# A change to a kernel

A Trainium2 kernel in Tile for eight cores. Each change is traced through the code before it is run; then its result is given, and at the end why.

## The inputs

From the reference program:

~~~python
D_MODEL = 1024
BATCH = 1
SEQ = 512
DEPTH = 2
GRID_W = 64
CTX_LEN = 256
N_MIXERS = 2
N_HEADS = 16
N_KV_HEADS = 4
HEAD_DIM = 64
GROUP = N_HEADS // N_KV_HEADS
Q_WIDTH = N_HEADS * HEAD_DIM
KV_WIDTH = N_KV_HEADS * HEAD_DIM
WINDOW = 128
BLOCK = 128
SPAN = BLOCK + 2 * WINDOW
ROPE_BASE = 10000.0
AXIS_DIM = HEAD_DIM // 2
FOURIER_GROUPS = 4
FOURIER_GROUP_CH = D_MODEL // FOURIER_GROUPS
D_FF = 2816
N_MOD = 9
LN_EPS = 1e-5
ALPHA = (2.0 * DEPTH) ** 0.25
BETA = (8.0 * DEPTH) ** -0.25
NEG_INF = -1e30
N_ATTN_LAYERS = (DEPTH + N_MIXERS - 1) // N_MIXERS
N_FOURIER_LAYERS = (DEPTH + N_MIXERS - 2) // N_MIXERS
kernel_name = "hybrid_window_sink_gqa_fnet_macaron_deepnorm"
_drawn_inputs = setup_float32
def setup_float32(seed: int = 0) -> dict:
    key = jax.random.key(0)
    ks = jax.random.split(key, 16)
    def nrm(k, shape, s):
        return jax.random.normal(k, shape, jnp.float32) * s
    qkv_w = Q_WIDTH + 2 * KV_WIDTH
    return {
        "x": nrm(ks[0], (BATCH, SEQ, D_MODEL), 1.0),
        "c": nrm(ks[1], (BATCH, D_MODEL), 1.0),
        "ctx": nrm(ks[2], (BATCH, CTX_LEN, D_MODEL), 1.0),
        "c_ctx": nrm(ks[3], (D_MODEL,), 1.0),
        "mod_w": nrm(ks[4], (DEPTH, D_MODEL, N_MOD * D_MODEL), D_MODEL ** -0.5),
        "mod_b": nrm(ks[5], (DEPTH, N_MOD * D_MODEL), 0.02),
        "ln_g": 1.0 + nrm(ks[6], (DEPTH, 3, D_MODEL), 0.02),
        "ln_b": nrm(ks[7], (DEPTH, 3, D_MODEL), 0.02),
        "ffn_wi": nrm(ks[8], (DEPTH, 2, D_MODEL, 2 * D_FF), D_MODEL ** -0.5),
        "ffn_wo": nrm(ks[9], (DEPTH, 2, D_FF, D_MODEL), BETA * D_FF ** -0.5),
        "attn_wqkv": nrm(ks[10], (N_ATTN_LAYERS, D_MODEL, qkv_w), D_MODEL ** -0.5),
        "attn_bqkv": nrm(ks[11], (N_ATTN_LAYERS, qkv_w), 0.02),
        "attn_wo": nrm(ks[12], (N_ATTN_LAYERS, Q_WIDTH, D_MODEL), BETA * Q_WIDTH ** -0.5),
        "attn_sink": nrm(ks[13], (N_ATTN_LAYERS, N_HEADS), 1.0),
        "fourier_wo": nrm(ks[14], (N_FOURIER_LAYERS, D_MODEL, D_MODEL), BETA * D_MODEL ** -0.5),
    }
def setup_float32(seed=0):
    import zlib
    import numpy as np
    out = dict(_drawn_inputs(seed))
    spreads = {}
    factors = {'mod_b': 4.112, 'attn_bqkv': 8.0, 'attn_sink': 8.0}
    for name, (base, spread) in spreads.items():
        noise = np.random.default_rng([zlib.crc32(name.encode()), seed]).standard_normal(out[name].shape)
        drawn = base * np.exp(spread * noise) if base else spread * noise
        out[name] = __import__('jax').numpy.asarray(drawn.astype(out[name].dtype))
    for name, factor in factors.items():
        out[name] = (out[name] * factor).astype(out[name].dtype)
    return out
def setup_inputs():
    return {k: jnp.asarray(v).astype(jnp.bfloat16) for k, v in setup_float32(0).items()}
~~~

## The kernel

This version passes the check below. Parts that the changes do not touch are left out, as marked.

~~~python
import math
import ml_dtypes
import numpy as np
import concourse.bass as bass
import concourse.tile as tile
from concourse import mybir
BF = mybir.dt.bfloat16
F32 = mybir.dt.float32
I32 = mybir.dt.int32
ACT = mybir.ActivationFunctionType
ALU = mybir.AluOpType
AX = mybir.AxisListType
# ... lines 13 to 15 left out
ALPHA = 4.0 ** 0.25
EPS = 1e-5
NEG = -1e30
FJ = [(0, 128), (128, 128), (256, 96)]
# ... lines 20 to 28 left out
def _tables():
    bf = ml_dtypes.bfloat16
    ident = np.eye(128, dtype=np.float32)
    row, col = np.arange(128)[:, None], np.arange(128)[None, :]
# ... lines 33 to 44 left out
    small = np.concatenate([ident, upper, lower] + sels, axis=1).astype(bf)
# ... lines 46 to 63 left out
    return small, rope, csg, csl
def kernel(tc, ins, outs):
    nc = tc.nc
    out = outs[0]
    small_np, rope_np, csg_np, csl_np = _tables()
    small_d = nc.inline_tensor(small_np, name="tab_small")
# ... lines 70 to 76 stand in the diff
        for _ in range(n):
            if not pending:
                return
            for d in pending.pop(0)():
                tc.add_manual_dep(
                    d.ins, inst.ins.name,
                    mybir.DependencyInfo(mybir.DependencyClass.Sync, mybir.DependencyReason.DATA),
                    reason="spread the loads",
                )
    with (
        tc.sbuf_pool(name="const", bufs=1) as cp,
        tc.sbuf_pool(name="wts", bufs=2) as wp,
        tc.sbuf_pool(name="work", bufs=2) as wk,
# ... lines 90 to 111 stand in the diff
        ):
            sems = list(col.sems)
            def exchange(dst, src, **kw):
                sem = sems.pop(0)
# ... lines 116 to 124 stand in the diff
            m_lo = small[:, 256:384]
# ... lines 126 to 134 stand in the diff
                so = ins["ffn_wo"][l, i]
                def wi(t, off, c0, c1):
                    if k not in wi_t:
                        wi_t[k] = (wp.tile([128, 8, 352], BF, name="wa"), wp.tile([128, 8, 352], BF, name="wg"))
                    return [nc.sync.dma_start(out=wi_t[k][t][:, c0:c1, :],
                                              in_=si[:, c0:c1, bass.ds(pid * 352 + off, 352)])]
                def wo(j0, j1):
                    if k not in wo_t:
                        wo_t[k] = wp.tile([128, 3, 1024], BF, name="wo")
                    w = wo_t[k]
                    if j0 == 2:
# ... lines 146 to 152 stand in the diff
                return [nc.sync.dma_start(out=modw[:, c0:c1], in_=ins["mod_w"][l, :, c0:c1])]
            wqkv = cp.tile([128, 8, 256], BF, name="wqkv")
            wsrc = ins["attn_wqkv"][0].rearrange("(c p) f -> p c f", p=128)
            bqkv = cp.tile([128, 2], BF, name="bqkv")
            sink_b = cp.tile([128, 2], BF, name="sink_b")
            rope = cp.tile([128, 512], BF, name="rope")
            awo = cp.tile([128, 1024], BF, name="awo")
            csg = cp.tile([128, 2, 256], BF, name="csg")
            fwo = cp.tile([128, 1024], BF, name="fwo")
            ab = ins["attn_bqkv"][0]
            csl_box = []
            def load_csl(i):
                if not csl_box:
                    csl_box.append(cp.tile([128, 2, 4, 512], BF, name="csl", tag="x_raw"))
# ... lines 167 to 192 left out
            nc.scalar.activation(sc[:], cc[:], ACT.Silu)
            vecs = cp.tile([128, 3, 96], F32, name="vecs")
            def vec_T(i, rows):
                ps = misc_bank([128, 128], BF)
                nc.tensor.transpose(ps[:, 0:rows], vec_raw[0:rows, i, :], ident[0:rows, 0:rows])
                nc.vector.tensor_copy(vecs[:, i, 0:rows], ps[:, 0:rows])
            modv = [cp.tile([128, 72, 2], F32, name="modv0"), cp.tile([128, 72, 1], F32, name="modv1")]
            def mods_send(l, k0, k1, rx, nv):
                nk = k1 - k0
                ps = misc_bank([128, nk * nv])
                for k in range(nk):
# ... lines 204 to 211 stand in the diff
                red = wk.tile([128, nk * nv], F32, name="mod_red")
                nc.vector.tensor_reduce(red[:], rx[:].rearrange("p r f -> p f r"), axis=AX.X, op=ALU.add)
                nc.vector.tensor_tensor(dst, red[:].rearrange("p (k v) -> p k v", v=nv),
                                        vecs[:, l, k0:k1].unsqueeze(2).to_broadcast([128, nk, nv]), op=ALU.add)
# ... lines 216 to 222 stand in the diff
                for b in (b0, b0 + 1):
                    ps = mm_bank([128, 8, 128], BF)
                    for c in range(8):
                        nc.tensor.transpose(ps[:, c, :], x_raw[:, b, c * 128:(c + 1) * 128], ident)
                    if b % 2:
                        nc.vector.tensor_copy(xT[:, :, b, :], ps[:])
                    else:
                        nc.scalar.copy(xT[:, :, b, :], ps[:])
                for b in (b0, b0 + 1):
                    nc.vector.tensor_scalar(XA[:, :, b, :], xT[:, :, b, bass.ds(pidv * 16, 16)], ALPHA, None, op0=ALU.mult)
            def mod_x(b0, v, eng):
                for c, e in enumerate(eng):
                    o = xT[:, c, b0:b0 + 2, :]
                    if e == "A":
                        nc.scalar.activation(o, o, ACT.Identity, bias=modv[0][:, c, v:v + 1], scale=sc1[:, c, v:v + 1])
# ... lines 238 to 353 stand in the diff
            def lnrow(kind, l, i):
# ... lines 355 to 369 stand in the diff
                return t[:]
# ... lines 371 to 393 stand in the diff
            for k, l, i in ((1, 0, 1), (2, 1, 0)):
                for ls in load_ffn(k, l, i):
                    pending += ls
                if k == 2:
                    pending += [load_fourier, lambda: load_csl(0), lambda: load_csl(1)]
            for ls in load_ffn(3, 1, 1):
                pending += ls
# ... lines 401 to 428 stand in the diff
            qT = cp.tile([65, 4, 2, 128], BF, name="qT")
            kT = cp.tile([65, 6, 128], BF, name="kT")
# ... lines 431 to 438 stand in the diff
            oT = cp.tile([128, 4, 128], BF, name="oT")
            def qkv(b0, nb):
                n, T = nb * 16, nb * 128
                rhs = ag_rhs(b0)
                evs = {}
                for which in ((1, 0) if b0 < 4 else (1,)):
                    ps = mm_bank([128, T])
                    for c in range(8):
                        nc.tensor.matmul(ps[:], wqkv[:, c, which * 128:(which + 1) * 128], rhs(c), start=c == 0, stop=c == 7)
                    ev = wk.tile([128, nb, 8, 16], BF, name=f"qkv_ev{which}", tag=f"qkv_ev{which}")
# ... lines 449 to 451 left out
                for which in evs:
                    ev = evs[which]
                    evf = ev[:].rearrange("p b r t -> p (b r t)")
                    for h in ((0, 1) if which == 0 else (0,)):
# ... lines 456 to 460 left out
                        else:
                            rt = wk.tile([128, T], BF, name="rt", tag="rt")
                            nc.vector.tensor_tensor(rt[:], pr[:], rope[:, b0 * 128:b0 * 128 + T], op=ALU.mult)
                            nc.vector.tensor_tensor(dst, rt[0:64, :].rearrange("p (b t) -> p b t", b=nb),
                                                    rt[64:128, :].rearrange("p (b t) -> p b t", b=nb), op=ALU.add)
                    if which == 1:
                        pv = mm_bank([128, nb, 64], BF)
                        for b in range(nb):
                            nc.tensor.transpose(pv[:, b, :], ev[64:128, b].rearrange("p r t -> p (r t)"), ident[64:128, 64:128])
                        nc.scalar.copy(vt[:, b0:b0 + nb, 0:64], pv[:])
# ... lines 471 to 489 stand in the diff
                negm = negms[b]
                pm = misc_bank([65, 2, 128])
                for h in range(2):
                    nc.tensor.matmul(pm[:, h, :], negm[:, h, :], ident, start=True, stop=True)
                nc.scalar.copy(qT[64:65, b], pm[64:65])
                es = wk.tile([128, 2], F32, name="es")
                nc.vector.tensor_tensor(es[:], negm[:, :, 64], sink_b[:], op=ALU.add)
                qa = qT[:, b]
                PT = wk.tile([128, 5, 2, 128], BF, name="PT")
                for i0 in range(0, len(keys), 2):
# ... lines 500 to 512 left out
            def weigh(b):
                PT, es = probs.pop(b)
                keys = keys_of(b)
# ... lines 516 to 523 left out
                for h in range(2):
                    nc.vector.tensor_scalar(on[:, h, :], po[:, h, 0:64], den[:, h:h + 1], None, op0=ALU.mult)
                probs[b] = on
            def turn(b):
                on = probs.pop(b)
                pt = misc_bank([128, 128], BF)
                nc.tensor.transpose(pt[:], on[:].rearrange("p h d -> p (h d)"), ident)
                pump(nc.vector.tensor_copy(oT[:, b, :], pt[:]))
            def oT_rhs(b0, nb):
                return oT[:, b0:b0 + nb, :].rearrange("p b (r t) -> p r b t", r=8)
# ... lines 534 to 549 stand in the diff
            exp_scores(1)
            weigh(1)
            exp_scores(2)
            turn(1)
            gate_a = modvec(0, 5)
            proj(awo, oT_rhs(0, 2), 32, gate_a, rs_buf[0])
            scores_max(3)
# ... lines 557 to 586 stand in the diff
            csl = csl_box[0]
            AB = cp.tile([128, 4, 256], BF, name="AB")
            def dft_ch(b0, nb):
                fr = fr_buf[b0].rearrange("p r (c b t) -> p c b r t", c=2, b=nb)
                hc = wk.tile([128, 2, nb, 128], BF, name="hc")
                nc.vector.tensor_copy(hc[:, 0].rearrange("p b (r t) -> p b r t", r=8), fr[:, 0])
                nc.scalar.copy(hc[:, 1].rearrange("p b (r t) -> p b r t", r=8), fr[:, 1])
                for b in range(nb):
                    ps = mm_bank([128, 256])
                    for c in range(2):
                        nc.tensor.matmul(ps[:], hc[:, c, b, :], csg[:, c, :], start=c == 0, stop=c == 1)
                    if b % 2:
                        nc.vector.tensor_copy(AB[:, b0 + b, :], ps[:])
                    else:
# ... lines 601 to 609 stand in the diff
            gate2 = half_gate(1, 2, "g2")
            fT = cp.tile([128, 4, 128], BF, name="fT")
            for half in range(2):
                ps = mm_bank([128, 256])
                for i in range(8):
                    b, t = i // 2, i % 2
                    nc.tensor.matmul(ps[:], AB[:, b, t * 128:(t + 1) * 128], csl[:, t, b, half * 256:(half + 1) * 256],
                                     start=i == 0, stop=i == 7)
                nc.vector.tensor_copy(fT[:, half * 2:half * 2 + 2, :], ps[:].rearrange("p (b t) -> p b t", b=2))
            for half in range(2):
                proj(fwo, fT[:, half * 2:half * 2 + 2, :].rearrange("p b (r t) -> p r b t", r=8), 32, gate,
# ... lines 621 to 632 stand in the diff
                        nc.tensor.transpose(ps[:, c, :], h[:, c, :], ident)
                    o = wk.tile([n, 1024], BF, name="o_row", tag=f"o_row{n}", bufs=1)
                    nc.vector.tensor_copy(o[:, 0:512], ps[:, 0:4, :].rearrange("p c d -> p (c d)"))
                    nc.scalar.copy(o[:, 512:1024], ps[:, 4:8, :].rearrange("p c d -> p (c d)"))
                    fin_t = fin[b0 // 2]
                    exchange(fin_t[0:n], o[:], repeat="R p f -> S p R f")
                    for b in range(nb):
                        nc.sync.dma_start(
                            out=out[0, (b0 + b) * 128:(b0 + b + 1) * 128, :].rearrange("(r t) d -> t r d", r=8),
# ... lines 642 to 648 stand in the diff
~~~

## The check

Each version is built for the chip and then run in the instruction-level simulator with its race detector on. The run must end, and the outputs must be finite and agree with the reference within bounds. A version can fail by a data race, a semaphore race, a deadlock, NaN or inf, wrong values, a read of memory that it has not written, or a refusal by the build. The simulator fills memory that was never written with NaN and refuses most reads of bytes that still belong to an earlier tile. Tile gives a tile its slot at its first write; tiles of one tag take their slots in the order in which the code first writes them, while other ready work may be reordered; a deadlock over slots is found when the kernel is built. The race detector takes semaphore waits and drains, with what follows from them, as order. Queue order serves between TensorE's matmuls and transposes, except in the row-tile case below; on another engine it does not order a compute instruction's write after an earlier compute instruction's read, whatever the distance. It also counts as data races, when nothing orders them, two engines on one PSUM bank and 32-partition quadrant, reads included; two matmuls from different row tiles of one tiling mode into one bank and quadrant; and two Pool instructions in which different Q7 cores both read or both write the same 16 partitions, the cores being counted from each operand's start partition. A wait on an engine's compute instruction covers its earlier compute instructions. Most reads of SBUF or PSUM bytes last written under another tensor's name are refused, padding included.

## Change 1, to the kernel above

~~~diff
--- before.py
+++ after.py
@@ -70,7 +70,6 @@
     rope_d = nc.inline_tensor(rope_np, name="tab_rope")
     csg_d = nc.inline_tensor(csg_np, name="tab_csg")
     csl_d = nc.inline_tensor(csl_np, name="tab_csl")
-    pid = nc.sync.partition_id()
     pidv = nc.vector.partition_id()
     pending = []
     def pump(inst, n=1):
@@ -90,22 +89,21 @@
         tc.psum_pool(name="psum", bufs=1) as pp,
     ):
         def mm_bank(shape, dt=F32):
-            return pp.tile(shape, dt, name="mm", tag="mm", bufs=3)
-        def two_banks(shape, dt=F32):
-            return pp.tile(shape, dt, name="big", tag="big", bufs=2)
+            return pp.tile(shape, dt, name="mm", tag="mm", bufs=7)
         def misc_bank(shape, dt=F32):
             return pp.tile(shape, dt, name="misc", tag="misc", bufs=1)
         chunks = [(0, 2), (2, 2)]
         modw = cp.tile([128, 9216], BF, name="modw")
         fin = [modw[0:32, 0:8192].rearrange("p (r f) -> p r f", r=8), cp.tile([32, 8, 1024], BF, name="fin_1")[:]]
-        mod_rx = [cp.tile([128, 8, w], F32, name=f"mod_rx{i}") for i, w in enumerate((48, 96, 72))]
-        rs_buf = {b0: cp.tile([128, 8, nb * 128], BF, name=f"rs_{b0}")[:] for b0, nb in chunks + [(4, 2)]}
-        ag_buf = {b0: cp.tile([128, 8, nb * 128], BF, name=f"ag_{b0}")[:] for b0, nb in chunks + [(4, 2)]}
+        mod_rx = [cp.tile([128, 8, w], F32, name=f"mod_rx{i}") for i, w in enumerate((32, 16, 96, 72))]
+        rs_buf = {b0: [cp.tile([128, 8, nb * 64], BF, name=f"rs_{b0}_{i}")[:] for i in range(2)] for b0, nb in chunks + [(4, 2)]}
+        ag_buf = {b0: [cp.tile([128, 8, nb * 64], BF, name=f"ag_{b0}_{i}")[:] for i in range(2)] for b0, nb in chunks + [(4, 2)]}
         fr_buf = {b0: cp.tile([128, 8, nb * 32], BF, name=f"fr_{b0}")[:] for b0, nb in chunks}
         shared = fin + [t[:] for t in mod_rx]
-        for d in (rs_buf, ag_buf, fr_buf):
-            shared += list(d.values())
-        n_ex = 3 + 2 * (3 + 5 * len(chunks))
+        for d in (rs_buf, ag_buf):
+            shared += [t for v in d.values() for t in v]
+        shared += list(fr_buf.values())
+        n_ex = 4 + 4 + len(chunks) * (5 * 2 + 4 * 2 + 2)
         with (
             tc.manual_schedule(),
             tc.collective(replica_groups=GROUPS, shared_outs=shared, sems=n_ex) as col,
@@ -116,9 +114,10 @@
                 inc = col.remote_dma_broadcast_einops(dst, src, remote_sem=sem, **kw)
                 col.wait_inc(sem, inc, acquire=[dst])
             cc = cp.tile([128, 2], BF, name="cc")
-            nc.scalar.dma_start(out=modw[:, 0:3072], in_=ins["mod_w"][0, :, 0:3072])
-            nc.scalar.dma_start(out=cc[:, 0:1], in_=ins["c"][0, :].unsqueeze(1))
-            nc.scalar.dma_start(out=cc[:, 1:2], in_=ins["c_ctx"][:].unsqueeze(1))
+            nc.sync.dma_start(out=modw[:, 0:2048], in_=ins["mod_w"][0, :, 0:2048])
+            nc.scalar.preload_act_table(ACT.Silu)
+            nc.sync.dma_start(out=cc[:, 0:1], in_=ins["c"][0, :].unsqueeze(1))
+            nc.sync.dma_start(out=cc[:, 1:2], in_=ins["c_ctx"][:].unsqueeze(1))
             small = cp.tile([128, 640], BF, name="small")
             ident = small[:, 0:128]
             m_up = small[:, 128:256]
@@ -126,9 +125,11 @@
             sel = [small[:, 384:512], small[:, 512:640]]
             x_raw = cp.tile([128, 6, 1024], BF, name="x_raw", tag="x_raw")
             vec_raw = cp.tile([96, 3, 128], BF, name="vec_raw")
+            nc.sync.dma_start(out=small[:, 0:128], in_=small_d[:, 0:128])
+            nc.sync.dma_start(out=x_raw[:, 4, :], in_=ins["ctx"][0, 0:128])
+            nc.sync.dma_start(out=x_raw[:, 5, :], in_=ins["ctx"][0, 128:256])
             nc.sync.dma_start(out=vec_raw[0:72, 0, :], in_=ins["mod_b"][0, :].rearrange("(k p) -> k p", p=128))
-            nc.sync.dma_start(out=small[:, 0:128], in_=small_d[:, 0:128])
-            nc.sync.dma_start(out=x_raw[:, 4:6, :], in_=ins["ctx"][0].rearrange("(b p) d -> p b d", p=128))
+            pid = nc.sync.partition_id()
             wi_t, wo_t = {}, {}
             def load_ffn(k, l, i):
                 si = ins["ffn_wi"][l, i].rearrange("(c p) f -> p c f", p=128)
@@ -146,7 +147,7 @@
                         return [nc.sync.dma_start(out=w[0:96, 2, :], in_=so[256:352, :])]
                     return [nc.sync.dma_start(out=w[:, j0, :], in_=so[j0 * 128:(j0 + 1) * 128, :])]
                 parts = [lambda t=t, off=off, c0=c0: wi(t, off, c0, c0 + 4)
-                         for c0 in (0, 4) for t, off in ((1, 2816), (0, 0))]
+                         for t, off in ((1, 2816), (0, 0)) for c0 in (0, 4)]
                 return parts, [lambda j=j: wo(j, j + 1) for j in range(3)]
             ls_i, ls_o = load_ffn(0, 0, 0)
             def load_mod(l, c0, c1):
@@ -204,8 +205,9 @@
                     nc.tensor.matmul(ps[:, k * nv:(k + 1) * nv], modw[:, (k0 + k) * 128:(k0 + k + 1) * 128],
                                      sc[:, 0:nv], start=True, stop=True)
                 tx = cp.tile([128, nk * nv], F32, name=f"mod_tx{l}_{k0}")
-                nc.vector.tensor_copy(tx[:], ps[:])
+                cpy = nc.vector.tensor_copy(tx[:], ps[:])
                 exchange(rx[:], tx[:], repeat="R p f -> S p R f")
+                return cpy
             def mods_recv(l, k0, k1, rx, nv):
                 nk = k1 - k0
                 dst = modv[l][:, k0:k1, :]
@@ -216,7 +218,7 @@
             def modvec(l, j, v=0):
                 return modv[l][:, j * 8:(j + 1) * 8, v]
             xT = cp.tile([128, 8, 6, 128], BF, name="xT")
-            XA = cp.tile([128, 8, 6, 16], BF, name="XA")
+            XA = cp.tile([128, 8, 6, 16], F32, name="XA")
             sc1 = cp.tile([128, 8, 2], F32, name="sc1")
             g_half = cp.tile([128, 8, 2], F32, name="g_half")
             def prep_x(b0):
@@ -238,116 +240,120 @@
                     else:
                         g = nc.vector if e == "V" else nc.gpsimd
                         g.tensor_scalar(o, o, sc1[:, c, v:v + 1], modv[0][:, c, v:v + 1], op0=ALU.mult, op1=ALU.add)
-            def evac_pair(k, src, ps, c, gate):
-                d0 = src[:, :, c, :]
-                d1 = src[:, :, c + 1, :]
-                i0 = ps[:, 0, :].rearrange("p (s t) -> p s t", s=8)
-                i1 = ps[:, 1, :].rearrange("p (s t) -> p s t", s=8)
-                if k == 1:
-                    nc.scalar.activation(d0, i0, ACT.Identity, scale=gate[:, c:c + 1])
-                    return nc.scalar.activation(d1, i1, ACT.Identity, scale=gate[:, c + 1:c + 2])
-                nc.scalar.activation(d0, i0, ACT.Identity, scale=gate[:, c:c + 1])
-                return nc.vector.tensor_scalar(d1, i1, gate[:, c + 1:c + 2], None, op0=ALU.mult)
+            def evac(c, src, ps, gate):
+                d = src[:, :, c % 4, :]
+                i = ps.rearrange("p (s t) -> p s t", s=8)
+                if c % 2:
+                    return nc.vector.tensor_scalar(d, i, gate[:, c:c + 1], None, op0=ALU.mult)
+                return nc.scalar.activation(d, i, ACT.Identity, scale=gate[:, c:c + 1])
             def run(hooks, p):
                 for f in hooks.get(p, ()):
                     f()
+            def reduce_out(n, gate, rs_dst, matmuls, loads, hooks):
+                T = 8 * n
+                for half in range(2):
+                    src = wk.tile([128, 8, 4, n], BF, name="rs_src", tag=f"rs_src{n}", bufs=3)
+                    for c in range(half * 4, half * 4 + 4):
+                        ps = mm_bank([128, T])
+                        matmuls(ps, c)
+                        last = evac(c, src, ps[:], gate)
+                        run(hooks, f"d{c}")
+                    exchange(rs_dst[half], src[:].rearrange("p s c t -> p s (c t)"), rearrange="R p S f -> S p R f")
+                pump(last, loads)
             def ffn(wid, rhs, n, gate, rs_dst, hooks={}, loads=4):
                 T = 8 * n
                 wa, wg = wi_t[wid]
                 wo = wo_t[wid]
                 hid = wk.tile([128, 3, T], BF, name="hid", tag=f"hid{n}")
                 for j, (f0, m) in enumerate(FJ):
-                    ps = mm_bank([128, 2, T])
-                    for t, w in ((1, wg), (0, wa)):
-                        for c in range(8):
-                            nc.tensor.matmul(ps[0:m, t, :], w[:, c, f0:f0 + m], rhs(c), start=c == 0, stop=c == 7)
+                    pg = mm_bank([128, T])
+                    for c in range(8):
+                        nc.tensor.matmul(pg[0:m, :], wg[:, c, f0:f0 + m], rhs(c), start=c == 0, stop=c == 7)
                     sg = wk.tile([128, T], BF, name="sg", tag=f"sg{n}")
-                    nc.scalar.activation(sg[0:m, :], ps[0:m, 1, :], ACT.Silu)
-                    nc.vector.tensor_tensor(hid[0:m, j, :], ps[0:m, 0, :], sg[0:m, :], op=ALU.mult)
-                    run(hooks, f"u{j}")
-                src = wk.tile([128, 8, 8, n], BF, name="rs_src", tag=f"rs_src{n}")
-                for half in range(2):
-                    ps = two_banks([128, 2, 2, 256])
-                    for cp2 in range(2):
-                        c0 = half * 4 + cp2 * 2
-                        for q in range(2):
-                            c = c0 + q
-                            for j, (f0, m) in enumerate(FJ):
-                                nc.tensor.matmul(ps[:, cp2, q, 0:T], wo[0:m, j, c * 128:(c + 1) * 128], hid[0:m, j, :],
-                                                 start=j == 0, stop=j == 2)
-                        last = evac_pair(cp2 + half * 2, src, ps[:, cp2, :, 0:T], c0, gate)
-                        run(hooks, f"d{half * 2 + cp2}")
-                exchange(rs_dst, src[:].rearrange("p s c t -> p s (c t)"), rearrange="R p S f -> S p R f")
-                pump(last, loads)
-            def proj(wo, rhs_ap, n, gate, rs_dst, loads=2):
-                T = 8 * n
-                src = wk.tile([128, 8, 8, n], BF, name="rs_src", tag=f"rs_src{n}")
-                for cp2 in range(4):
-                    ps = mm_bank([128, 2, T])
-                    for q in range(2):
-                        c = cp2 * 2 + q
-                        nc.tensor.matmul(ps[:, q, :], wo[:, c * 128:(c + 1) * 128], rhs_ap, start=True, stop=True)
-                    last = evac_pair(cp2, src, ps, cp2 * 2, gate)
-                exchange(rs_dst, src[:].rearrange("p s c t -> p s (c t)"), rearrange="R p S f -> S p R f")
-                pump(last, loads)
-            def bc(v, n):
-                return v.unsqueeze(2).to_broadcast([128, 8, n])
+                    nc.scalar.activation(sg[0:m, :], pg[0:m, :], ACT.Silu)
+                    run(hooks, f"g{j}")
+                    pa = mm_bank([128, T])
+                    for c in range(8):
+                        nc.tensor.matmul(pa[0:m, :], wa[:, c, f0:f0 + m], rhs(c), start=c == 0, stop=c == 7)
+                    run(hooks, f"a{j}")
+                    nc.vector.tensor_tensor(hid[0:m, j, :], pa[0:m, :], sg[0:m, :], op=ALU.mult)
+                    run(hooks, f"h{j}")
+                def matmuls(ps, c):
+                    for j, (f0, m) in enumerate(FJ):
+                        nc.tensor.matmul(ps[:], wo[0:m, j, c * 128:(c + 1) * 128], hid[0:m, j, :],
+                                         start=j == 0, stop=j == 2)
+                reduce_out(n, gate, rs_dst, matmuls, loads, hooks)
+            def proj(wo, rhs_ap, n, gate, rs_dst, loads=2, hooks={}):
+                def matmuls(ps, c):
+                    nc.tensor.matmul(ps[:], wo[:, c * 128:(c + 1) * 128], rhs_ap, start=True, stop=True)
+                reduce_out(n, gate, rs_dst, matmuls, loads, hooks)
             def layer_norm(rx, n, xa, prm, h_out, keep=True):
-                W = 8 * n
+                W = 4 * n
                 zz = wk.tile([128, 8, 2, n], BF, name="zz", tag=f"zz{n}")
                 z = zz[:, :, 0, :]
-                box = []
-                def gather():
-                    s1 = wk.tile([128, 4, W], BF, name="s1", tag=f"s1{n}", bufs=1)
-                    nc.vector.tensor_tensor(s1[:], rx[:, 0:4, :], rx[:, 4:8, :], op=ALU.add)
+                box = {}
+                def gather(i):
+                    r = rx[i]
+                    cs = slice(i * 4, i * 4 + 4)
+                    s1 = wk.tile([128, 4, W], BF, name="s1", tag=f"s1{n}")
+                    nc.vector.tensor_tensor(s1[:], r[:, 0:4, :], r[:, 4:8, :], op=ALU.add)
                     s2 = wk.tile([128, 2, W], BF, name="s2", tag=f"s2{n}")
                     nc.vector.tensor_tensor(s2[:], s1[:, 0:2, :], s1[:, 2:4, :], op=ALU.add)
                     s3 = wk.tile([128, W], BF, name="s3", tag=f"s3{n}")
                     nc.vector.tensor_tensor(s3[:], s2[:, 0, :], s2[:, 1, :], op=ALU.add)
-                    nc.vector.tensor_tensor(z, s3[:].rearrange("p (c t) -> p c t", c=8), xa, op=ALU.add)
-                    nc.scalar.activation(zz[:, :, 1, :], z, ACT.Square)
+                    nc.vector.tensor_tensor(z[:, cs], s3[:].rearrange("p (c t) -> p c t", c=4), xa[:, cs], op=ALU.add)
+                    nc.scalar.activation(zz[:, cs, 1, :], z[:, cs], ACT.Square)
                 def stats():
                     ps = misc_bank([128, 2, n])
-                    box.append(ps)
+                    box["ps"] = ps
                     for c in range(8):
                         nc.tensor.matmul(ps[:], ones[:], zz[:, c], start=c == 0, stop=c == 7)
-                def finish():
-                    mu, e2 = box[0][:, 0, :], box[0][:, 1, :]
-                    v = wk.tile([128, n], F32, name="v", tag=f"v{n}")
-                    t = wk.tile([128, n], F32, name="t", tag=f"t{n}")
-                    y = wk.tile([128, n], F32, name="y", tag=f"y{n}")
-                    m = wk.tile([128, n], F32, name="m", tag=f"m{n}")
-                    yb = wk.tile([128, 2, n], BF, name="yb", tag=f"yb{n}")
+                def rdev():
+                    mu, e2 = box["ps"][:, 0, :], box["ps"][:, 1, :]
+                    v, t, y, m, mr = (wk.tile([128, n], F32, name=f"ln_{k}", tag=f"ln_{k}{n}") for k in "vtymr")
                     nc.vector.tensor_copy(m[:], mu)
-                    nc.vector.scalar_tensor_tensor(v[:], mu, -1.0, m[:], op0=ALU.mult, op1=ALU.mult)
-                    nc.vector.tensor_tensor(v[:], v[:], e2, op=ALU.add)
-                    nc.vector.tensor_scalar(v[:], v[:], 0.0, EPS, op0=ALU.max, op1=ALU.add)
+                    nc.vector.tensor_tensor(t[:], m[:], m[:], op=ALU.mult)
+                    nc.vector.scalar_tensor_tensor(v[:], e2, EPS, t[:], op0=ALU.add, op1=ALU.subtract)
+                    nc.vector.tensor_scalar(v[:], v[:], EPS, None, op0=ALU.max)
                     nc.vector.tensor_scalar(y[:].bitcast(I32), v[:].bitcast(I32), -0.5, 1597463007.0, op0=ALU.mult, op1=ALU.add)
-                    for it in range(2):
-                        nc.vector.scalar_tensor_tensor(t[:], y[:], -0.5, y[:], op0=ALU.mult, op1=ALU.mult)
-                        nc.vector.tensor_tensor(t[:], t[:], v[:], op=ALU.mult)
-                        nc.vector.scalar_tensor_tensor(y[:] if it == 0 else yb[:, 0, :], t[:], 1.5, y[:], op0=ALU.add, op1=ALU.mult)
-                    nc.vector.tensor_tensor(yb[:, 1, :], m[:], yb[:, 0, :], op=ALU.mult)
-                    zn = wk.tile([128, 8, n], BF, name="zn", tag=f"zn{n}")
-                    nc.vector.tensor_tensor(zn[:], z, yb[:, 0:1, :].to_broadcast([128, 8, n]), op=ALU.mult)
-                    nc.vector.tensor_tensor(zn[:], zn[:], yb[:, 1:2, :].to_broadcast([128, 8, n]), op=ALU.subtract)
+                    nc.vector.tensor_tensor(t[:], y[:], y[:], op=ALU.mult)
+                    nc.vector.tensor_tensor(t[:], t[:], v[:], op=ALU.mult)
+                    nc.vector.scalar_tensor_tensor(t[:], t[:], -10.0 / 3.0, t[:], op0=ALU.add, op1=ALU.mult)
+                    nc.vector.scalar_tensor_tensor(y[:], t[:], 5.0, y[:], op0=ALU.add, op1=ALU.mult)
+                    nc.vector.tensor_tensor(mr[:], m[:], y[:], op=ALU.mult)
+                    box["y"], box["mr"] = y, mr
+                def apply():
+                    y, mr = box["y"], box["mr"]
                     G, B, GA, BA = prm
-                    hb = wk.tile([128, 8, n], BF, name="hb", tag=f"hb{n}")
-                    nc.vector.tensor_tensor(hb[:], zn[:], bc(G, n), op=ALU.mult)
-                    h_out(hb, B)
+                    zn = wk.tile([128, 8, n], F32, name="zn", tag=f"zn{n}")
+                    hb = wk.tile([128, 8, n], F32, name="hb", tag=f"hb{n}")
+                    H = [slice(0, 4), slice(4, 8)]
+                    def row(v):
+                        return v[:].unsqueeze(1).to_broadcast([128, 4, n])
+                    def col(v, cs):
+                        return v[:, cs].unsqueeze(2).to_broadcast([128, 4, n])
+                    for cs in H:
+                        nc.vector.tensor_tensor(zn[:, cs], z[:, cs], row(y), op=ALU.mult)
+                    for cs in H:
+                        nc.vector.tensor_tensor(zn[:, cs], zn[:, cs], row(mr), op=ALU.subtract)
+                    for cs in H:
+                        nc.vector.tensor_tensor(hb[:, cs], zn[:, cs], col(G, cs), op=ALU.mult)
+                    for i, cs in enumerate(H):
+                        h_out(i, hb[:, cs], col(B, cs))
                     if keep:
-                        nc.gpsimd.tensor_tensor(zn[:], zn[:], bc(GA, n), op=ALU.mult)
-                        nc.gpsimd.tensor_tensor(xa, zn[:], bc(BA, n), op=ALU.add)
-                return gather, stats, finish
+                        for cs in H:
+                            nc.gpsimd.tensor_tensor(zn[:, cs], zn[:, cs], col(GA, cs), op=ALU.mult)
+                            nc.gpsimd.tensor_tensor(xa[:, cs], zn[:, cs], col(BA, cs), op=ALU.add)
+                return lambda: gather(0), lambda: gather(1), stats, rdev, apply
             def ln_ag(b0, nb, prm):
                 n = nb * 16
-                h = wk.tile([128, 8, n], BF, name="h", tag=f"h{n}")
-                def h_out(hb, B):
-                    nc.vector.tensor_tensor(h[:], hb[:], bc(B, n), op=ALU.add)
-                    exchange(ag_buf[b0], h[:].rearrange("p c t -> p (c t)"), repeat="R p f -> S p R f")
+                def h_out(i, hb, B):
+                    h = wk.tile([128, 4, n], BF, name="h", tag=f"h{n}", bufs=4)
+                    nc.vector.tensor_tensor(h[:], hb, B, op=ALU.add)
+                    exchange(ag_buf[b0][i], h[:].rearrange("p c t -> p (c t)"), repeat="R p f -> S p R f")
                 return layer_norm(rs_buf[b0], n, xa_of(b0, nb), prm, h_out)
-            def hooked(steps, at=("u0", "u1", "u1")):
-                hooks = {}
+            def hooked(steps, at=("a0", "a0", "a1", "h1", "h2", "d0"), extra={}):
+                hooks = {k: list(v) for k, v in extra.items()}
                 for p, f in zip(at, steps):
                     hooks.setdefault(p, []).append(f)
                 return hooks
@@ -355,15 +361,16 @@
                 o = (48 if kind == "b" else 0) + (l * 3 + i) * 8
                 return vecs[:, 2, o:o + 8]
             def ln_params(l, i, ml, mj, v, nm):
-                p = cp.tile([128, 2, 8], F32, name=f"lnp_{nm}")
-                pb = cp.tile([128, 4, 8], BF, name=f"lnpb_{nm}")
+                p = cp.tile([128, 4, 8], F32, name=f"lnp_{nm}")
                 g, b = lnrow("g", l, i), lnrow("b", l, i)
-                nc.vector.scalar_tensor_tensor(pb[:, 0], modvec(ml, 3 * mj + 1, v), 1.0, g, op0=ALU.add, op1=ALU.mult)
-                nc.vector.scalar_tensor_tensor(p[:, 1], modvec(ml, 3 * mj + 1, v), 1.0, b, op0=ALU.add, op1=ALU.mult)
-                nc.vector.tensor_tensor(pb[:, 1], p[:, 1], modvec(ml, 3 * mj, v), op=ALU.add)
-                nc.vector.tensor_scalar(pb[:, 2], g, ALPHA, None, op0=ALU.mult)
-                nc.vector.tensor_scalar(pb[:, 3], b, ALPHA, None, op0=ALU.mult)
-                return pb[:, 0], pb[:, 1], pb[:, 2], pb[:, 3]
+                t = wk.tile([128, 8], F32, name="lnp_t")
+                nc.vector.tensor_scalar(t[:], modvec(ml, 3 * mj + 1, v), 1.0, None, op0=ALU.add)
+                nc.vector.tensor_tensor(p[:, 1], t[:], b, op=ALU.mult)
+                nc.vector.scalar_tensor_tensor(p[:, 0], t[:], 0.375, g, op0=ALU.mult, op1=ALU.mult)
+                nc.vector.tensor_tensor(p[:, 1], p[:, 1], modvec(ml, 3 * mj, v), op=ALU.add)
+                nc.vector.tensor_scalar(p[:, 2], g, 0.375 * ALPHA, None, op0=ALU.mult)
+                nc.vector.tensor_scalar(p[:, 3], b, ALPHA, None, op0=ALU.mult)
+                return p[:, 0], p[:, 1], p[:, 2], p[:, 3]
             def half_gate(l, j, nm):
                 t = cp.tile([128, 8], F32, name=f"gate_{nm}")
                 nc.vector.tensor_scalar(t[:], modvec(l, 3 * j + 2), 0.5, None, op0=ALU.mult)
@@ -371,23 +378,23 @@
             def xa_of(b0, nb):
                 return XA[:, :, b0:b0 + nb, :].rearrange("p c b t -> p c (b t)")
             def ag_rhs(b0):
-                t = ag_buf[b0].rearrange("p r (c t) -> p c r t", c=8)
-                return lambda c: t[:, c]
+                t = [v.rearrange("p r (c t) -> p c r t", c=4) for v in ag_buf[b0]]
+                return lambda c: t[c // 4][:, c % 4]
+            cpy = mods_send(0, 0, 16, mod_rx[0], 2)
+            prep_x(4)
             vec_T(0, 72)
-            prep_x(4)
-            mods_send(0, 0, 24, mod_rx[0], 2)
-            for f in ls_i + ls_o:
-                f()
-            nc.sync.dma_start(out=x_raw[:, 0:2, :], in_=ins["x"][0, 0:256, :].rearrange("(b p) d -> p b d", p=128))
-            load_mod(0, 3072, 6144)
-            load_mod(0, 6144, 9216)
-            nc.sync.dma_start(out=vec_raw[0:48, 2, :], in_=ins["ln_g"].rearrange("l i (k p) -> (l i k) p", p=128))
-            nc.sync.dma_start(out=vec_raw[48:96, 2, :], in_=ins["ln_b"].rearrange("l i (k p) -> (l i k) p", p=128))
-            nc.sync.dma_start(out=x_raw[:, 2:4, :], in_=ins["x"][0, 256:512, :].rearrange("(b p) d -> p b d", p=128))
-            mods_recv(0, 0, 24, mod_rx[0], 2)
+            def load_x(b):
+                return [nc.sync.dma_start(out=x_raw[:, b:b + 2, :],
+                                          in_=ins["x"][0, b * 128:b * 128 + 256, :].rearrange("(b p) d -> p b d", p=128))]
+            def load_ln():
+                return [nc.sync.dma_start(out=vec_raw[0:48, 2, :], in_=ins["ln_g"].rearrange("l i (k p) -> (l i k) p", p=128)),
+                        nc.sync.dma_start(out=vec_raw[48:96, 2, :], in_=ins["ln_b"].rearrange("l i (k p) -> (l i k) p", p=128))]
+            pending += [ls_i[0], ls_i[1], lambda: load_mod(0, 2048, 3072), ls_i[2], ls_i[3], lambda: load_x(0)] + ls_o
+            pump(cpy, len(pending))
+            mods_recv(0, 0, 16, mod_rx[0], 2)
             nc.vector.tensor_scalar(sc1[:], modv[0][:, 8:16, :], 1.0, None, op0=ALU.add)
             mod_x(4, 1, "VAVGVAVV")
-            nc.vector.tensor_scalar(g_half[:], modv[0][:, 16:24, :], 0.5, None, op0=ALU.mult)
+            pending += [lambda: load_mod(0, 3072, 6144), lambda: load_mod(0, 6144, 9216), load_ln, lambda: load_x(2)]
             pending += [load_kv, load_attn_small, load_q, lambda: [nc.sync.dma_start(out=awo[:], in_=ins["attn_wo"][0])],
                         lambda: [nc.sync.dma_start(out=vec_raw[0:72, 1, :], in_=ins["mod_b"][1, :].rearrange("(k p) -> k p", p=128))]]
             pending += [lambda i=i: load_mod(1, i * 2304, (i + 1) * 2304) for i in range(4)]
@@ -401,28 +408,30 @@
             def rhs0(b0):
                 v = xT[:, :, b0:b0 + 2, :].rearrange("p c b (r t) -> p c r b t", r=8)
                 return lambda c: v[:, c]
-            def mod_a():
-                mod_x(0, 0, "VAVVVAVG")
-            def mod_b():
-                mod_x(2, 0, "VAVVVAVG")
-            ffn(0, rhs0(4), 32, g_half[:, :, 1], rs_buf[4], {"u1": [lambda: prep_x(0), mod_a]}, loads=0)
+            def gate_recv():
+                mods_recv(0, 16, 24, mod_rx[1], 2)
+                nc.vector.tensor_scalar(g_half[:], modv[0][:, 16:24, :], 0.5, None, op0=ALU.mult)
             prm = {}
-            def more_mods():
-                mods_send(0, 24, 72, mod_rx[1], 2)
-                vec_T(2, 96)
-            def more_mods2():
-                mods_recv(0, 24, 72, mod_rx[1], 2)
+            def params0():
+                mods_recv(0, 24, 72, mod_rx[2], 2)
                 prm["c"] = ln_params(0, 0, 0, 1, 1, "c")
                 prm["f1"] = ln_params(0, 0, 0, 1, 0, "f1")
-            ln_c = []
-            def ln_c_gather():
-                more_mods()
-                more_mods2()
-                ln_c.extend(ln_ag(4, 2, prm["c"]))
-                ln_c[0]()
-            ffn(0, rhs0(0), 32, g_half[:, :, 0], rs_buf[0],
-                {"u0": [ln_c_gather], "u1": [lambda: ln_c[1](), lambda: ln_c[2]()], "u2": [lambda: prep_x(2), mod_b]}, loads=4)
-            ffn(0, rhs0(2), 32, g_half[:, :, 0], rs_buf[2], hooked(ln_ag(0, 2, prm["f1"])), loads=6)
+            ffn(0, rhs0(4), 32, g_half[:, :, 1], rs_buf[4], {
+                "a0": [lambda: mods_send(0, 16, 24, mod_rx[1], 2)],
+                "a1": [gate_recv], "h1": [lambda: prep_x(0)], "h2": [lambda: mod_x(0, 0, "VAVGVAVG")]}, loads=4)
+            ffn(0, rhs0(0), 32, g_half[:, :, 0], rs_buf[0], {
+                "a1": [lambda: mods_send(0, 24, 72, mod_rx[2], 2), lambda: vec_T(2, 96)],
+                "h0": [lambda: prep_x(2)], "h1": [lambda: mod_x(2, 0, "AGAGAGAV")],
+                "d3": [params0]}, loads=5)
+            late = {}
+            def mk(nm, b0, p):
+                late[nm] = ln_ag(b0, 2, prm[p])
+            mk("c", 4, "c")
+            mk("a", 0, "f1")
+            C, A = late["c"], late["a"]
+            ffn(0, rhs0(2), 32, g_half[:, :, 0], rs_buf[2], {
+                "g0": [C[0], C[1]], "a0": [C[2]], "h0": [C[3], C[4]],
+                "h1": [A[0], A[1]], "a2": [A[2]], "h2": [A[3], A[4]]}, loads=4)
             bq = cp.tile([128, 2], F32, name="bq")
             nc.vector.tensor_scalar(bq[:, 0:1], bqkv[:, 0:1], 0.125, None, op0=ALU.mult)
             nc.vector.tensor_copy(bq[:, 1:2], bqkv[:, 1:2])
@@ -431,8 +440,6 @@
             nc.gpsimd.memset(kT[64:65, :, :], 1.0)
             vt = cp.tile([128, 6, 65], BF, name="vt")
             nc.gpsimd.memset(vt[:, :, 64:65], 1.0)
-            one_row = cp.tile([1, 128], BF, name="one_row")
-            nc.gpsimd.memset(one_row[:], 1.0)
             negms = [cp.tile([128, 2, 65], BF, name=f"negm{b}") for b in range(4)]
             for t in negms:
                 nc.gpsimd.memset(t[:], 0.0)
@@ -471,19 +478,25 @@
             def keys_of(b):
                 return [4, 5] + [k for k in (b - 1, b, b + 1) if 0 <= k < 4]
             def scores_max(b):
-                keys = keys_of(b)
-                nk = len(keys) * 128
+                win = keys_of(b)[2:]
+                per = 1 if len(win) == 3 else 2
+                mx = wk.tile([128, 2, 2], F32, name="mx")
+                pc = mm_bank([128, 2, 256])
                 for h in range(2):
-                    ps = two_banks([128, 1024])
-                    q = qT[0:64, b, h, :]
-                    nc.tensor.matmul(ps[:, 0:256], q, kT[0:64, 4:6, :], start=True, stop=True)
-                    for wi, kb in enumerate(keys[2:]):
-                        o = 256 + 128 * wi
-                        if kb != b:
-                            nc.tensor.matmul(ps[:, o:o + 128], ident, m_lo if kb < b else m_up, start=True, stop=False)
-                        nc.tensor.matmul(ps[:, o:o + 128], q, kT[0:64, kb, :], start=kb == b, stop=True)
-                    nc.tensor.matmul(ps[:, nk:nk + 1], one_row[:], sink_b[0:1, h:h + 1], start=True, stop=True)
-                    nc.vector.tensor_reduce(negms[b][:, h, 64:65], ps[:, 0:nk + 1], axis=AX.X, op=ALU.max, negate=True)
+                    nc.tensor.matmul(pc[:, h, :], qT[0:64, b, h, :], kT[0:64, 4:6, :], start=True, stop=True)
+                nc.vector.tensor_reduce(mx[:, 0, :], pc[:], axis=AX.X, op=ALU.max)
+                for h0 in range(0, 2, per):
+                    pw = mm_bank([128, per, len(win) * 128])
+                    for h in range(h0, h0 + per):
+                        for wi, kb in enumerate(win):
+                            o = pw[:, h - h0, wi * 128:wi * 128 + 128]
+                            if kb != b:
+                                nc.tensor.matmul(o, ident, m_lo if kb < b else m_up, start=True, stop=False)
+                            nc.tensor.matmul(o, qT[0:64, b, h, :], kT[0:64, kb, :], start=kb == b, stop=True)
+                    nc.vector.tensor_reduce(mx[:, 1, h0:h0 + per], pw[:], axis=AX.X, op=ALU.max)
+                nc.vector.tensor_tensor(mx[:, 0, :], mx[:, 0, :], mx[:, 1, :], op=ALU.max)
+                nc.vector.tensor_tensor(mx[:, 0, :], mx[:, 0, :], sink_b[:], op=ALU.max)
+                nc.vector.tensor_scalar(negms[b][:, :, 64], mx[:, 0, :], -1.0, None, op0=ALU.mult)
             probs = {}
             def exp_scores(b):
                 keys = keys_of(b)
@@ -534,16 +547,17 @@
             lnb = ln_ag(2, 2, prm["f1"])
             qkv(4, 2)
             lnb[0]()
+            lnb[1]()
             qkv(0, 2)
-            lnb[1]()
+            lnb[2]()
+            lnb[3]()
+            lnb[4]()
             scores_max(0)
-            lnb[2]()
             vec_T(1, 72)
+            mods_send(1, 0, 72, mod_rx[3], 1)
             exp_scores(0)
-            mods_send(1, 0, 72, mod_rx[2], 1)
             weigh(0)
             turn(0)
-            mods_recv(1, 0, 72, mod_rx[2], 1)
             qkv(2, 2)
             scores_max(1)
             scores_max(2)
@@ -557,30 +571,30 @@
             weigh(2)
             exp_scores(3)
             turn(2)
+            mods_recv(1, 0, 72, mod_rx[3], 1)
             prm["at"] = ln_params(0, 1, 0, 2, 0, "at")
             weigh(3)
             turn(3)
             lna = ln_ag(0, 2, prm["at"])
             proj(awo, oT_rhs(2, 2), 32, gate_a, rs_buf[2])
-            lna[0]()
+            for f in lna:
+                f()
             gate = half_gate(0, 2, "f2")
             prm["f2"] = ln_params(0, 2, 1, 0, 0, "f2")
             gate1 = half_gate(1, 0, "g1")
             prm["g1"] = ln_params(1, 0, 1, 1, 0, "g1")
-            lna[1]()
-            lna[2]()
             ffn(1, ag_rhs(0), 32, gate, rs_buf[0], hooked(ln_ag(2, 2, prm["at"])))
             ffn(1, ag_rhs(2), 32, gate, rs_buf[2], hooked(ln_ag(0, 2, prm["f2"])))
             def ln_fr(b0, nb):
                 n = nb * 16
                 h = wk.tile([128, 4, 2, 2 * n], BF, name="hf", tag=f"hf{n}")
-                def h_out(hb, B):
+                def h_out(i, hb, B):
                     for d in range(2):
-                        nc.vector.tensor_tensor(h[:, :, d, :].rearrange("p g (c t) -> p g c t", c=2),
-                                                hb[:].rearrange("p (g c) t -> p g c t", g=4),
-                                                B.rearrange("p (g c) -> p g c", g=4).unsqueeze(3).to_broadcast([128, 4, 2, n]),
-                                                op=ALU.add)
-                    exchange(fr_buf[b0], h[:].rearrange("p g d f -> p (g d) f"), rearrange="R p S f -> S p R f")
+                        nc.vector.tensor_tensor(h[:, 2 * i:2 * i + 2, d, :].rearrange("p g (c t) -> p g c t", c=2),
+                                                hb.rearrange("p (g c) t -> p g c t", g=2),
+                                                B.rearrange("p (g c) t -> p g c t", g=2), op=ALU.add)
+                    if i == 1:
+                        exchange(fr_buf[b0], h[:].rearrange("p g d f -> p (g d) f"), rearrange="R p S f -> S p R f")
                 return layer_norm(rs_buf[b0], n, xa_of(b0, nb), prm["g1"], h_out)
             ffn(2, ag_rhs(0), 32, gate1, rs_buf[0], hooked(ln_ag(2, 2, prm["f2"])))
             ffn(2, ag_rhs(2), 32, gate1, rs_buf[2], hooked(ln_fr(0, 2)), loads=5)
@@ -601,9 +615,11 @@
                         nc.scalar.copy(AB[:, b0 + b, :], ps[:])
             lnf = ln_fr(2, 2)
             lnf[0]()
+            lnf[1]()
             dft_ch(0, 2)
-            lnf[1]()
             lnf[2]()
+            lnf[3]()
+            lnf[4]()
             prm["fo"] = ln_params(1, 1, 1, 2, 0, "fo")
             dft_ch(2, 2)
             gate = modvec(1, 5)
@@ -621,12 +637,14 @@
                      rs_buf[half * 2], loads=4)
             for f in ln_ag(0, 2, prm["fo"]):
                 f()
-            gl, bl = lnrow("g", 1, 2), lnrow("b", 1, 2)
+            gl = cp.tile([128, 8], F32, name="gl")
+            nc.vector.tensor_scalar(gl[:], lnrow("g", 1, 2), 0.375, None, op0=ALU.mult)
+            gl, bl = gl[:], lnrow("b", 1, 2)
             def ln_out(b0, nb):
                 n = nb * 16
                 h = wk.tile([128, 8, n], BF, name="h", tag=f"h{n}")
-                def h_out(hb, B):
-                    nc.vector.tensor_tensor(h[:], hb[:], bc(B, n), op=ALU.add)
+                def h_out(i, hb, B):
+                    nc.vector.tensor_tensor(h[:, i * 4:i * 4 + 4], hb, B, op=ALU.add)
                 def send():
                     ps = mm_bank([n, 8, 128], BF)
                     for c in range(8):
@@ -642,7 +660,7 @@
                             in_=fin_t[b * 16:(b + 1) * 16])
                 return (*layer_norm(rs_buf[b0], n, xa_of(b0, nb), (gl, bl, None, None), h_out, keep=False), send)
             ffn(3, ag_rhs(0), 32, gate2, rs_buf[0], hooked(ln_ag(2, 2, prm["fo"])))
-            ffn(3, ag_rhs(2), 32, gate2, rs_buf[2], hooked(ln_out(0, 2), ("u0", "u1", "u1", "u2")))
+            ffn(3, ag_rhs(2), 32, gate2, rs_buf[2], hooked(ln_out(0, 2), ("a0", "a0", "a1", "h1", "h2", "d7")))
             for f in ln_out(2, 2):
                 f()
             assert not pending, len(pending)
~~~

### Trace

1. The diff, in order.
 - `pid` moves below the first loads, on the same engine.
 - PSUM: `mm` goes from 3 to 7 slots, `big` (2 slots) is removed, `misc` stays at 1.
 - `mod_rx` becomes four tiles of widths 32, 16, 96, 72. `rs_buf` and `ag_buf` become two half tiles per chunk. `n_ex` is rewritten.
 - First loads move to the sync queue, and `ffn_wi` parts are reordered.
 - `mods_send` returns its copy. `XA` becomes F32.
 - `ffn`, `proj` and `layer_norm` are rewritten around `reduce_out`, with one exchange per half. LN becomes five steps, and its rsqrt uses one cubic step.
 - `ln_params` carries 0.375. Start-up loads go through `pending`.
 - Layer-0 FFN hooks are rearranged. `scores_max` uses `mm` banks and drops `one_row`.
 - `ln_fr`, `ln_out` and the calls between them follow the new step tuple.

2. PSUM space. `mm_bank` has 7 slots and `misc_bank` has 1, so 8 slots. The largest `mm` tiles are `[128, 8, 128]` BF (2048 bytes), `[128, 2, 256]` F32 (2048 bytes) and, for `per` = 2, `[128, 2, 256]` F32. With three window keys `per` is 1, giving 384 × 4 = 1536 bytes. Each fits the 2 KiB bank, and the Trainium skill's PSUM page gives 8 banks per partition. Space closes exactly.

3. The rsqrt. With t = y·y·v, the code forms (t − 10/3)·t, then (that + 5)·y. The cubic step is y·(15 − 10t + 3t²)/8 = 0.375·y·(t² − 10t/3 + 5). Is the 0.375 lost anywhere? `mr` is m·y, also unscaled, so `zn` is (z − m)·y unscaled. `p[:, 0]` carries 0.375, `p[:, 2]` carries `0.375 * ALPHA`, and the final `gl` is multiplied by 0.375. The biases `p[:, 1]` and `p[:, 3]` do not carry it, correctly. The values agree.

4. Variance. `(e2 + EPS) - m*m`, then a max with EPS: positive, so the integer seed sees a positive float. `mu` and `e2` come from one PSUM tile, each as the single PSUM input of its instruction. Legal.

5. Layout of the halves. `src` is `[128, 8, 4, n]`, sent as `p s (c t)`, width 4n = 128 for n = 32. `rs_buf` has nb·64 = 128 columns. `gather(i)` reads `r[:, 0:4, :]` with W = 128 and writes `z[:, cs]`. `ag_rhs` picks `t[c // 4][:, c % 4]`. For c = 0, 5, 7 this gives halves 0, 1, 1 with inner 0, 1, 3. The shapes agree.

6. Hooks. `hooked` zips five LN steps with six places, so `d0` is dropped. `ln_out` has six steps, the last at `d7`. The names `a0`, `a1`, `h1`, `h2`, `d0`..`d7` are all run in `ffn` or `reduce_out`. Every LN step is therefore executed, and each `h_out(i, ...)` runs for i = 0 and 1.

7. Semaphores. `sems = list(col.sems)` comes from `tc.collective(..., sems=n_ex)`, and every call of `exchange` executes `sem = sems.pop(0)`. Does the new constant cover every exchange? First the old formula, as a calibration: 3 + 2·(3 + 5·2) = 29. Old calls: mods 3; reduces: ffn 0 three chunks, then attention projection, ffn 1, ffn 2, Fourier projection and ffn 3 at two each, 3 + 10 = 13; gathers: `c` one, `f1`, `at`, `f2`, `fo` two each, 9; `fr` 2; `fin` 2. The sum is 29, equal to the old constant, so the count of calls is sound and the old list emptied exactly.

8. The new constant: `n_ex = 4 + 4 + len(chunks) * (5 * 2 + 4 * 2 + 2)` with two chunks gives 8 + 2·20 = 48.

9. The new calls.
 - `mods_send`: (0,0,16), (0,16,24), (0,24,72), (1,0,72): 4.
 - Context chunk 4: `reduce_out` sends 2, `ln_ag` sends 2: 4.
 - Per chunk 0 or 2, reduces: ffn 0, attention `proj`, ffn 1, ffn 2, Fourier `proj`, ffn 3. That is six calls of `reduce_out`, each with `exchange(rs_dst[half], ...)` inside `for half in range(2)`: 12.
 - Per chunk, gathers: `f1`, `at`, `f2`, `fo`, each two: 8.
 - Per chunk, `fr` once (guarded by `if i == 1`) and `fin` once: 2.
 
 The total is 4 + 4 + 2·(12 + 8 + 2) = 52. The constant has `5 * 2` where six reduces occur: four semaphores short.

10. Could one of the six be absent? `ffn(0, rhs0(0), ...)` and `ffn(0, rhs0(2), ...)` write `rs_buf[0]` and `rs_buf[2]`. `proj(awo, ...)` appears for `oT_rhs(0, 2)` and `oT_rhs(2, 2)`. ffn 1, 2 and 3 are each called twice, and `proj(fwo, ...)` loops over two halves. Six per chunk stands. Nothing in the printed `exchange` returns a semaphore to the list.

11. Where it runs out. The last exchanges, in code order: the `fo` gathers of chunk 0 (2), then ffn 3 on chunk 0 with two gathers of chunk 2 and two reduces, then ffn 3 on chunk 2 with `fin` at `d7` and two reduces, then the last `fin`. After the `fo` gathers of chunk 0, 52 − 8 = 44 have been used. ffn 3 on chunk 0 uses 45 to 48. In ffn 3 on chunk 2 the half-0 exchange is the 49th, and `sems.pop(0)` meets an empty list. Python raises IndexError while the kernel is being traced.

12. Remaining places, briefly. Tag `h32` is asked for with `bufs=4` in `ln_ag` and by default in `ln_out`; the Trainium skill does not say how that is treated, so it is left open. `scores_max` reads `sink_b[:]` on 128 partitions, which `exp_scores` already read that way. GpSimd in `apply` touches only SBUF tiles (`zn`, `XA`, `p`), so the skill's no-PSUM rule for GpSimd holds. `g_half` is written by `gate_recv` at `a1`, before the first `evac` at `d0`.

13. Weighing. The shortage of four semaphores is fixed by Python counts alone and occurs on every schedule, before anything is simulated. No other place examined produced a fault that would come earlier. The forecast is that the build stops with an exhausted semaphore list, unless the collective supplies more than the number requested.

Verdict before the run: the build refuses it (chance of passing: 4 in 100).

### Result

The version was refused by the build.

~~~text
AssertionError: In a pool, same tags must have the same bufs, align_bytes and offset, but bufs 2 != 4 or align_bytes 32 != 32 or offset None != None for h32
~~~

## Trying a fix

The message sets two requests for tag `h32` in one pool against each other: bufs 2 != 4. With n = 32, `ln_ag` asks for `tag=f"h{n}", bufs=4`, which the change added; `ln_out` keeps `tag=f"h{n}"` and takes 2 from `wk`. Align 32 and offset None agree. Step 12 saw the pair but left it open. `ln_out(0, 2)` makes its tile while the argument of the last `ffn` is evaluated, after 48 exchanges, so this assertion comes before the empty list of steps 9 to 11. One count is needed for both requests. Four keeps the change's buffering of halves, so `ln_out` takes `bufs=4`. The shortage stands right behind it: 52 calls of `exchange` against 48 semaphores. The factor of reduces becomes 6.

~~~diff
--- before.py
+++ after.py
@@ -104,5 +104,5 @@
             shared += [t for v in d.values() for t in v]
         shared += list(fr_buf.values())
-        n_ex = 4 + 4 + len(chunks) * (5 * 2 + 4 * 2 + 2)
+        n_ex = 4 + 4 + len(chunks) * (6 * 2 + 4 * 2 + 2)
         with (
             tc.manual_schedule(),
@@ -643,5 +643,5 @@
             def ln_out(b0, nb):
                 n = nb * 16
-                h = wk.tile([128, 8, n], BF, name="h", tag=f"h{n}")
+                h = wk.tile([128, 8, n], BF, name="h", tag=f"h{n}", bufs=4)
                 def h_out(i, hb, B):
                     nc.vector.tensor_tensor(h[:, i * 4:i * 4 + 4], hb, B, op=ALU.add)
~~~

Both requests for `h32` now name 4 buffers, and 8 + 2·22 = 52 semaphores match the 52 exchanges. Four slots sized for `[128, 8, 32]` BF take 2048 bytes per partition, 1024 more than four half-size slots, which should fit. Pending loads also empty: the printed pumps exceed the printed entries. The risk left is a race, deadlock or wrong value in the rewritten hooks and LN, which the refused build never reached. Chance of passing: 73 in 100.

The patched version passed the check.

The run confirms that the two edits together pass; neither was tested alone, and the patched version was not run on a chip. The patch cures the fault for the check and gives up no part of the change, only slot space, since `ln_out` now shares four slots. A tag of its own for the tile of `ln_out` would remove the conflict too, at the price of separate slots.

## Why change 1 failed

The rule comes from the message: in a pool, all tiles of one tag must ask for the same `bufs`, `align_bytes` and `offset`; here only `bufs` differed. In the kernel before the change, `ln_ag` and `ln_out` both took the default of `wk`, so they agreed. The semaphore list has its own rule: every `exchange` pops one semaphore, so `n_ex` must be at least the number of exchanges. That shortage was not run by itself.

On a chip. The build refuses this version, so no program exists and nothing reaches a chip.

The trace in hindsight. The verdict was right, but by a cause that is not the one reported: steps 7 to 11 decided on the semaphore list. Their count stands, and the patched version has a semaphore for each exchange; the failure itself was not run.

Step 12 quoted the real pair, "`bufs=4` in `ln_ag` and by default in `ln_out`", and left it open; the result settles that doubt.

Step 13 is false in "No other place examined produced a fault that would come earlier": `ln_out(0, 2)` is evaluated before the 49th exchange, so the tag conflict comes first.

Step 11, "the half-0 exchange is the 49th", is right as a count, but this version never reaches that exchange. So its "Python raises IndexError" and step 13's forecast of "an exhausted semaphore list" did not come true.

To carry over. When a change gives one `tile` call of a tag its own `bufs`, find every other call in that pool whose tag string comes out the same, here `h32`, and compare their `bufs`. Where exchanges are split in halves, recount the calls against the semaphore constant.
